# A change to a kernel

A Trainium2 kernel in raw Bass. Each change is traced through the code before it is run; then its result is given, and at the end why.

## The inputs

From the reference program:

~~~python
D_MODEL = 1024
BATCH = 1
SEQ = 256
DEPTH = 2
DEC_BATCH = 8
DEC_SEQ = 4
PAST_LEN = 1024
PAGE_SIZE = 128
HEAD_DIM = 64
MIX_W = D_MODEL
CONV_CH = MIX_W // 4
CONV_WIDTH = 31
ATTN_GROUPS = ((128, 1), (512, 4), (2048, 16))
HEADS_PER_GROUP = (MIX_W - CONV_CH) // 2 // HEAD_DIM // len(ATTN_GROUPS)
ATTN_HEADS = HEADS_PER_GROUP * len(ATTN_GROUPS)
ATTN_W = ATTN_HEADS * HEAD_DIM
ATTN_SCALE = HEAD_DIM ** -0.5
RWKV_HEADS = (MIX_W - CONV_CH - ATTN_W) // HEAD_DIM
RWKV_W = RWKV_HEADS * HEAD_DIM
LORA_DECAY = 64
LORA_AAA = 64
LORA_GATE = 128
LNX_EPS = 64e-5
ROPE_THETA = 10000.0
MEM_TOKENS = 256
XATTN_HEADS = 4
XATTN_HEAD_DIM = D_MODEL // XATTN_HEADS
D_FF = 2816
NORM_EPS = 1e-6
A_COLS = 2 * CONV_CH
B_COLS = 3 * ATTN_W
C_COLS = 3 * RWKV_W + LORA_DECAY + LORA_AAA + LORA_GATE
IN_COLS = A_COLS + B_COLS + C_COLS
F32 = jnp.float32
kernel_name = 'hymba_conv_dilated_rwkv7_macaron_step'
~~~

The reference program's inputs, by name, type and shape:

~~~text
x_prompt: float32 [1, 256, 1024]
x_sample: float32 [8, 4, 1024]
cache_conv: float32 [2, 8, 30, 256]
cache_win1_k: float32 [2, 8, 128, 2, 64]
cache_win1_v: float32 [2, 8, 128, 2, 64]
cache_win2_k: float32 [2, 8, 512, 2, 64]
cache_win2_v: float32 [2, 8, 512, 2, 64]
cache_win3_k: float32 [2, 8, 1024, 2, 64]
cache_win3_v: float32 [2, 8, 1024, 2, 64]
state_shift: float32 [2, 8, 1408]
state_wkv: float32 [2, 8, 6, 64, 64]
cache_mem_k: float32 [2, 8, 256, 4, 256]
cache_mem_v: float32 [2, 8, 256, 4, 256]
mem_prompt: float32 [1, 256, 1024]
ffn1_norm: float32 [2, 1024]
ffn1_w_gate: float32 [2, 1024, 2816]
ffn1_w_up: float32 [2, 1024, 2816]
ffn1_w_down: float32 [2, 2816, 1024]
mix_norm: float32 [2, 1024]
w_in: float32 [2, 1024, 3072]
w_out: float32 [2, 1024, 1024]
conv_w: float32 [2, 31, 256]
conv_b: float32 [2, 256]
conv_ln_g: float32 [2, 256]
conv_ln_b: float32 [2, 256]
rwkv_shift_mix: float32 [2, 1408]
rwkv_w0: float32 [2, 384]
rwkv_w_up: float32 [2, 64, 384]
rwkv_a0: float32 [2, 384]
rwkv_a_up: float32 [2, 64, 384]
rwkv_g_up: float32 [2, 128, 384]
rwkv_k_k: float32 [2, 384]
rwkv_k_a: float32 [2, 384]
rwkv_r_k: float32 [2, 6, 64]
rwkv_lnx_g: float32 [2, 384]
rwkv_lnx_b: float32 [2, 384]
xattn_norm: float32 [2, 1024]
mem_norm: float32 [2, 1024]
xattn_w_q: float32 [2, 1024, 1024]
xattn_w_kv: float32 [2, 1024, 2048]
xattn_w_o: float32 [2, 1024, 1024]
ffn2_norm: float32 [2, 1024]
ffn2_w_gate: float32 [2, 1024, 2816]
ffn2_w_up: float32 [2, 1024, 2816]
ffn2_w_down: float32 [2, 2816, 1024]
final_norm: float32 [1024]
~~~

## The kernel

This version passes the check below. Parts that the changes do not touch are left out, as marked.

~~~python
from contextlib import ExitStack
import numpy as np
import concourse.bass as bass
from concourse import mybir
F32 = mybir.dt.float32
F32R = mybir.dt.float32r
ALU = mybir.AluOpType
ACT = mybir.ActivationFunctionType
AX_X = mybir.AxisListType.X
P = 128
DEPTH, D_MODEL, D_FF = 2, 1024, 2816
TP, DEC_BATCH, DEC_SEQ = 256, 8, 4
TS = DEC_BATCH * DEC_SEQ
T = TP + TS
PAST_LEN = 1024
MEM = 256
KT = D_MODEL // P
# ... lines 18 to 22 left out
G = len(GROUPS)
CACHED = tuple(min(w, PAST_LEN) for w, _ in GROUPS)
# ... lines 25 to 32 left out
K_SEQ = tuple(reversed(range(KT)))
# ... lines 34 to 37 left out
IN_BANKS = tuple((n + 4) % 7 for n in range(7))
# ... lines 39 to 41 left out
NC_TILES = 11
IN_TILES = 24
IN_SEQ = (10, 11, 12, 13, 14, 15, *range(10), *range(16, IN_TILES))
SLAB = 2048
NSLOT = 4
MEMK_EARLY = 5
K_SLABS, V_EARLY = 4, 1
COPY_BEHIND = tuple(("ffn1", _n) for _n in (4, 9, 14)) + tuple(("ffn2", _n) for _n in (3, 8, 13))
EARLY = KT // 2
PRESUM = {"ffn1": KT - 1, "mix": EARLY, "xattn": KT - 1, "ffn2": KT - 1}
# ... lines 52 to 55 left out
STAGES = (("ffn1", 33), ("in", 12), ("wink", 4), ("winv", 4), ("out", 4), ("q", 4), ("kv", 8),
          ("memk", 8), ("memv", 8), ("o", 4), ("ffn2", 33))
UNIT = SLAB // 2
NW = 3
VALUE_ORDER = (4, 5, 0, 1, 2, 3, 6, 7)
CACHES = ("wink", "winv", "memk", "memv")
def read_whole(name, i):
    return name in CACHES or (name == "kv" and i < K_SLABS)
ORDER = [(_name, _i) for _name, _n in STAGES for _i in range(_n)]
ORDER.remove(("out", 0))
ORDER.insert(ORDER.index(("wink", 0)), ("out", 0))
_first = ORDER.index(("in", 0))
ORDER[_first:_first + IN_TILES // 2] = [("in", _t // 2) for _t in IN_SEQ[::2]]
for _i, _next in ((3, ("wink", 0)), (2, ("wink", 2)), (1, ("winv", 0)), (0, ("out", 2))):
    ORDER.remove(("kv", _i))
    ORDER.insert(ORDER.index(_next), ("kv", _i))
for _i in range(V_EARLY):
    ORDER.remove(("kv", K_SLABS + _i))
    ORDER.insert(ORDER.index(("q", 0)), ("kv", K_SLABS + _i))
# ... lines 75 to 82 stand in the diff
ORDER += PARKED
SLAB_AT = {key: n for n, key in enumerate(ORDER)}
UNITS, NUNIT, UNIT_OF_SLAB = {}, 0, {}
for _n, (_name, _i) in enumerate(ORDER):
    if not read_whole(_name, _i):
# ... lines 88 to 90 left out
def value_unit(i):
    return UNIT_OF_SLAB[SLAB_AT["kv", K_SLABS + i // 2]] + i % 2
SLAB_OF_UNIT = {u + half: (n, half) for n, u in UNIT_OF_SLAB.items() for half in range(2)}
RUN_ENDS = (UNITS["out"], UNITS["o"], NUNIT)
EXTRA = UNITS["out"] + NW
# ... lines 96 to 102 left out
for _name, _n in (("ffn1", 8), ("mix", 8), ("xattn", 8), ("mem", 8), ("ffn2", 8), ("final", 8), ("conv_w", 2 * TAPS),
                  ("conv_b", 2), ("conv_g", 2), ("conv_beta", 2), ("shift", NC_TILES), ("w0", J), ("a0", J),
# ... lines 105 to 109 left out
for _name, _n in (("ident", P), ("ones", P), ("heads", P), ("turn", P), ("cos", T), ("sin", T), ("mask", 2 * G * TP),
                  ("mask_s", G * (P + TS)), ("ident64", HD), ("level1", 2 * HD), ("levels", len(LEVELS) * HD), ("strict", P), ("upper", P),
# ... lines 112 to 114 left out
def constants():
# ... lines 116 to 120 left out
    put("ident", np.eye(P))
# ... lines 122 to 155 left out
    put("ident64", blocks(np.eye(P)))
# ... lines 157 to 176 left out
    def done(self, ins, name=None):
        if ins is not self.last:
            n = 1 + self.left_out
            self.n += n
            ins.then_inc(self.sem, n)
            self.last, self.left_out = ins, 0
        if name is not None and self.recording:
            assert self.at.setdefault(name, self.n) == self.n, name
        return ins
# ... lines 186 to 197 left out
    def value(self, l, name):
        return l * self.total + (self.total + (self.known.get(name, 1) if self.known else 1))
# ... lines 200 to 203 left out
def program(nc, x_in, mem_in, stream, small, consts, conv_hist, wkv_in, copies, outs, known=None):
    (y_out, conv_out, kv_out, shift_out, wkv_p_out, wkv_s_out, memk_out, memv_out) = outs
    known = known or {}
    with ExitStack() as ctx:
# ... lines 208 to 211 left out
        banks8 = ctx.enter_context(nc.psum_tensor("bank", [P, 8, 512], F32))
        bank = [banks8[:, i, :] for i in range(8)]
        slots = sb("slots", [P, NSLOT, SLAB])
# ... lines 215 to 221 left out
        w_hi = ctx.enter_context(nc.sbuf_tensor("w_hi", [P, NW, UNIT], F32R))
        w_lo = ctx.enter_context(nc.sbuf_tensor("w_lo", [P, NW, UNIT], F32R))
# ... lines 224 to 236 left out
        def c(name, n, rows=P, at=0):
            return con[0:rows, CON[name] + at:CON[name] + at + n]
        ident, ones, heads = c("ident", P), c("ones", P), c("heads", P)
# ... lines 240 to 270 left out
        qx = take(KT, T)
        xq_lo = over("xq_lo", top[0], KT, T)
        pxT = take(4, 2, TP)
# ... lines 274 to 276 left out
        xstat = take(4, 9)
        top[0] = EXTRA_AT - KT * MEM - 24
# ... lines 279 to 285 stand in the diff
        qz_own = qz.rearrange("p k (b c) -> p k b c", b=DEC_BATCH)[:, :, :, 0:DEC_SEQ]
        hm_lo = over("hm_lo", top[0], KT, MEM)
# ... lines 288 to 291 left out
        pz = qx.rearrange("p k t -> p (k t)")[:, 0:2 * DEC_BATCH * 132].rearrange("p (k c) -> p k c", k=2)
# ... lines 293 to 295 left out
        xs = take(NC_TILES, T)
        qkv = take(3 * G, T)
# ... lines 298 to 317 left out
        k2 = xs[:, C_K:C_K + J, :]
# ... lines 319 to 326 left out
        blocks1 = [xs[:, 0:8, :].rearrange("p c t -> p (c t)")[:, i * HC:(i + 1) * HC] for i in range(6)]
# ... lines 328 to 346 left out
        vtok_s = tok[:, 2, :].rearrange("p (g d) -> p g d", g=G)
        sp_ = take(2, G * TP)
# ... lines 349 to 354 stand in the diff
        top[0] = astat_at
        astat = take(4, 6)
# ... lines 357 to 370 left out
        tensor_done, vector_done, scalar_done = sem("tensor_done"), sem("vector_done"), sem("scalar_done")
# ... lines 372 to 385 left out
        parked_landed = [sem(f"parked_landed{i}") for i in range(len(PARKED))]
        stored = sem("stored")
        copied = sem("copied")
        TL, VL, SL, PL = (Line(s, known.get(n)) for s, n in ((tensor_done, "t"), (vector_done, "v"), (scalar_done, "s"),
                                                             (pool_done, "p")))
        store_known = known.get("stores", {})
        stores = {}
        def store_value(l, name):
            return l * (16 * NSTORE) + 16 * store_known.get(name, 1)
        block = ctx.enter_context(nc.Block())
        @block.sync
        def _(sp):
            first, gains = CON["turn"], PAR["conv_w"]
            sp.dma_start(slots[:, 0, 0:UNIT], stream[0, 0, :, 0:UNIT]).then_inc(unit_landed, 16)
            sp.dma_start(par_all[:, 0, 0:gains], small[:, 0, 0:gains]).then_inc(par_landed, 16)
            sp.dma_start(x[:, 0:EARLY], x_in[:, 0:EARLY]).then_inc(x_landed[0], 16)
            sp.wait_ge(unit_landed, 16)
            sp.dma_start(x[:, EARLY:], x_in[:, EARLY:]).then_inc(x_landed[1], 16)
            sp.dma_start(slots[:, 0, UNIT:], stream[0, 0, :, UNIT:]).then_inc(slab_landed[0], 16)
            sp.wait_ge(x_landed[0], 16)
            sp.dma_start(con[:, 0:first], consts[:, 0:first]).then_inc(start_landed, 16)
            flat = stream.rearrange("l n p c -> (l n) p c")
            for l in range(DEPTH):
                for n in range(0 if l else 1, NSLAB):
                    held = n - NSLOT if n >= NSLOT else n + NSLOT * (ROUNDS - (n >= REST))
                    line, name = (VL, ("lo", UNIT_OF_SLAB[held] + 1)) if held in UNIT_OF_SLAB else (TL, ("slab", held))
                    sp.wait_ge(line.sem, line.value(l, name) if n >= NSLOT else line.value_before(l, name))
                    sp.dma_start(slots[:, n % NSLOT, :], stream[l, n]).then_inc(slab_landed[n % NSLOT], 16)
                    if l == 0 and n == NSLOT + 4:
                        sp.dma_start(con[:, first:], consts[:, first:]).then_inc(con_landed, 16)
# ... lines 416 to 425 stand in the diff
                        sp.dma_start(dst[l], src[l]).then_inc(copied, 16)
            per = KT // Y_PARTS
            for part in range(Y_PARTS):
                k = slice(part * per, (part + 1) * per)
                sp.wait_ge(vector_done, VL.value(DEPTH - 1, ("final", "h", k.stop - 1)))
                sp.dma_start(y_out[:, k], h[:, k]).then_inc(y_stored, 16)
            sp.wait_ge(copied, 16 * 6 * DEPTH)
            sp.wait_ge(y_stored, 16 * Y_PARTS)
        @block.gpsimd
        def _(pool):
            n_stores = [0]
            def store(dst, src, name):
                pool.dma_start(dst, src).then_inc(stored, 16)
# ... lines 439 to 449 left out
            for l in range(DEPTH):
# ... lines 451 to 497 left out
                PL.done(nc.gpsimd.memset(qbd, 0.0), "q_clear")
                pool.wait_ge(vector_done, VL.value(l, "shift_out"))
                store(shift_out[l], shift_o, "shift")
                pool.wait_ge(vector_done, VL.value(l, "roped"))
                pool.wait_ge(scalar_done, SL.value(l, ("in", IN_TILES - 1)))
                store(kv_out[l], qkv[:, G:3 * G, :], "kv")
# ... lines 504 to 507 left out
                pool.wait_ge(stored, store_value(l, "wkv_s"))
                pool.wait_ge(vector_done, VL.value(l, "rwkv_out"))
# ... lines 510 to 513 left out
                pool.wait_ge(scalar_done, SL.value(l, ("kx", K_SEQ[-1])))
# ... lines 515 to 521 left out
            pool.wait_ge(stored, 16 * NSTORE * DEPTH)
# ... lines 523 to 556 left out
        def _(pe):
# ... lines 558 to 563 left out
            for l in range(DEPTH):
# ... lines 565 to 575 left out
                def split(u, k):
                    pe.wait_ge(vector_done, VL.value(l, ("lo", u)) if u >= EARLY_UNITS else VL.value(l - 1, ("next", "lo", u)))
                    return tuple(w.rearrange("p (k c) -> p k c", k=k) for w in w_halves(l, u))
# ... lines 579 to 638 left out
                def columns(tag, first, tiles, src, src_name, banks, reader, waits_at=0, part=range(KT)):
# ... lines 640 to 713 left out
                def pair(ct, kind, banks):
# ... lines 715 to 789 left out
                def right_sides(ct):
                    claim(6, (SL, ("r", ct)))
                    pe.wait_ge(scalar_done, SL.value(l, ("tok", ct, 2)))
                    pe.wait_ge(vector_done, VL.value(l, ("pair", ct, 2, 1)))
                    if ct:
                        pe.wait_ge(vector_done, VL.value(l, ("state", 0)))
                    for j in range(J):
# ... lines 797 to 799 left out
                        for hh in range(2):
                            i = mm(o[:, hh * HD:(hh + 1) * HD], lak[:, hh, j * P:(j + 1) * P],
                                   toks[ct][:, 2, j * P + hh * HD:j * P + (hh + 1) * HD], start=ct == 0, stop=True,
                                   skip_group_check=True)
# ... lines 804 to 813 left out
                def outputs_and_state(ct):
# ... lines 815 to 818 left out
                    pe.wait_ge(vector_done, VL.value(l, ("pair", ct, 4, 1)))
# ... lines 820 to 986 left out
                for j in range(J):
                    o = bank[6][0:TS, j * P:(j + 1) * P]
                    mm(o, tmp_s[:, j * TS:(j + 1) * TS], ident, start=True, stop=False, skip_group_check=True)
                    for hh in range(2):
                        i = mm(o[:, hh * HD:(hh + 1) * HD], sm[TS:2 * TS, hh, 2, j * TS:(j + 1) * TS],
                               uv2[TS:2 * TS, j * P + hh * HD:j * P + (hh + 1) * HD], start=False, stop=True,
                               skip_group_check=True)
# ... lines 994 to 1007 left out
                for j in range(J):
                    for hh in range(2):
                        s_ = slice(j * P + hh * HD, j * P + (hh + 1) * HD)
                        oo = state_reads(1)[hh * HD:(hh + 1) * HD, j * DEC_BATCH:(j + 1) * DEC_BATCH]
                        i = mm(oo, uv2[0:2 * TS, s_], bt(sm[0:2 * TS, hh, 3, j * TS:(j + 1) * TS]), start=False, stop=True,
                               skip_group_check=True)
# ... lines 1014 to 1062 left out
                def scores(u):
# ... lines 1064 to 1066 left out
                    for g in range(G):
# ... lines 1068 to 1071 left out
                        i = mm(bank[b][:, o:o + n], qkv[r_, g, qt * P:(qt + 1) * P], qkv[r_, G + g, 0:n], start=True, stop=True)
                        if (qt == 1 and g == 1) or g == 2:
                            TL.done(i, ("scores", u, int(g == 2)))
                def turn_probs(u):
                    hh, qt = divmod(u, 2)
                    for kt in range(qt + 1):
                        claim(4 + kt, (SL, ("pT", u, kt)))
                        pe.wait_ge(vector_done, VL.value(l, ("probs", u)))
                        for g in range(G):
                            i = nc.tensor.transpose(bank[4 + kt][:, g * P:(g + 1) * P],
                                                    sp_[:, u % 2, g * (qt + 1) * P + kt * P:g * (qt + 1) * P + (kt + 1) * P], ident)
                        TL.done(i, ("pT", u, kt))
                def apply_probs(u):
# ... lines 1085 to 1087 left out
                    for g in range(G):
                        for kt in range(qt + 1):
                            pe.wait_ge(scalar_done, SL.value(l, ("pT", u, kt)))
                            i = mm(bank[b][hh * HD:(hh + 1) * HD, g * P:(g + 1) * P], vtok[:, kt, g, hh * HD:(hh + 1) * HD],
# ... lines 1092 to 1097 stand in the diff
                        pe.wait_ge(vector_done, VL.value(l, "q_rows"))
# ... lines 1099 to 1115 stand in the diff
                scores(1)
                conv_spread()
                ln_spread()
# ... lines 1119 to 1130 left out
                apply_probs(1)
                keys_on(2)
                cache_scores(3)
# ... lines 1134 to 1139 stand in the diff
                keys_on(5)
                claim(3, (SL, "psT"))
                claim(4, (SL, "psn"))
                pe.wait_ge(vector_done, VL.value(l, "s_probs"))
                for g in range(G):
                    o = g * (P + TS)
                    i = nc.tensor.transpose(bank[3][:, g * 64:(g + 1) * 64], ss[0:64, o:o + P], ident[0:64, 0:64])
                TL.done(i, "psT")
                for g in range(G):
                    o = g * (P + TS)
                    i = nc.tensor.transpose(bank[4][0:TS, g * 64:(g + 1) * 64], ss[0:64, o + P:o + P + TS], ident[0:64, 0:64])
                TL.done(i, "psn")
                claim(5, (SL, "s_out"))
                pe.wait_ge(scalar_done, SL.value(l, "psn"))
                for g in range(G):
                    mm(bank[5][0:64, g * P:(g + 1) * P], psn[0:TS, g, :], vtok_s[0:TS, g, :], start=g == 0, stop=False,
                       skip_group_check=True)
                pe.wait_ge(scalar_done, SL.value(l, "psT"))
                for pair_ in range(4):
# ... lines 1159 to 1167 stand in the diff
                other_tiles = (0, 1, *range(2 + G, KT))
                def out_part(t, tiles):
# ... lines 1170 to 1175 left out
                for t in range(NW):
                    claim(t, (VL, ("x_out", t)))
                for t in range(2):
                    out_part(t, other_tiles)
# ... lines 1180 to 1186 stand in the diff
                pe.wait_ge(vector_done, VL.value(l, "attn_lo"))
                for t in range(NW):
                    i = out_part(t, attn_tiles)
                    TL.done(i, ("unit", UNITS["out"] + t))
                    TL.done(i, ("out", "cols", t))
                columns("out", UNITS["out"], range(NW, KT), (h_hi, h_lo), lambda k: (VL, "attn_lo"), range(7),
# ... lines 1193 to 1211 left out
                sum_squares("xattn", squares=sqx)
                for n in range(V_EARLY):
                    values(n)
                columns("q", UNITS["q"], range(KT), (xq_hi, xq_lo), lambda k: (VL, ("xattn", "x_lo", k)), range(7),
                        lambda t: (VL, ("qx", t)))
                def sample_scores(b_):
                    if b_ == 0:
                        claim(4, (SL, ("xexp", 8)))
                    w = arrived(SLAB_AT["memk", b_]).rearrange("p (d m) -> p d m", d=KT)
                    for half in range(2):
                        for hd in range(4):
                            dt = 2 * hd + half
                            i = mm(bank[4][hd * 32:(hd + 1) * 32, 0:MEM], qz[:, dt, b_ * 32:(b_ + 1) * 32], w[:, dt, :],
                                   start=b_ == 0 and half == 0, stop=b_ == DEC_BATCH - 1 and half == 1, skip_group_check=True)
                    TL.done(i, ("slab", SLAB_AT["memk", b_]))
                    if b_ == DEC_BATCH - 1:
                        TL.done(i, ("xs", 8))
                pe.wait_ge(scalar_done, SL.value(l, ("kx", K_SEQ[-1])))
                for u in range(8):
                    hd, qt = divmod(u, 2)
                    if qt == 0:
                        claim(hd, (SL, ("xexp", u + 1)))
                    pe.wait_ge(vector_done, VL.value(l, ("qx", 2 * hd + 1)))
                    for dt in range(2):
                        i = mm(bank[hd][:, qt * MEM:(qt + 1) * MEM], qx[:, 2 * hd + dt, qt * P:(qt + 1) * P], kx[:, 2 * hd + dt, :],
                               start=dt == 0, stop=dt == 1)
                    TL.done(i, ("xs", u))
                sample_scores(0)
                sample_scores(1)
# ... lines 1241 to 1248 stand in the diff
                    pe.wait_ge(vector_done, VL.value(l, ("xprobs", unit_head(u))))
                    for kt in range(2):
                        i = nc.tensor.transpose(bank[b][:, kt * P:(kt + 1) * P], px[:, u, kt * P:(kt + 1) * P], ident)
                    TL.done(i, ("xpT", u))
                def prompt_half(hd, half):
                    if half == 0:
                        claim(hd, (VL, ("ox_lo", hd)))
                        pe.wait_ge(scalar_done, SL.value(l, ("xpT", 2 * hd + 1)))
                        if hd == 0:
                            pe.wait_ge(scalar_done, SL.value(l, ("vx", 7)))
                    dt = 2 * hd + half
                    for kt in range(2):
                        i = mm(bank[hd][:, half * TP:(half + 1) * TP], vx[:, kt, dt * P:(dt + 1) * P], pxT[:, hd, kt, :],
                               start=kt == 0, stop=kt == 1)
                    if half:
                        TL.done(i, ("ox", hd))
                def prompt_out(hd):
                    for half in range(2):
                        prompt_half(hd, half)
                def sample_values(batches):
                    for b_ in batches:
                        if b_ == VALUE_ORDER[0]:
                            claim(5, (SL, "oxs"))
                            pe.wait_ge(scalar_done, SL.value(l, ("xpT", 8)))
                        w = arrived(SLAB_AT["memv", b_]).rearrange("p (k c) -> p k c", k=2)
                        for kt in range(2):
                            for hd in range(4):
                                i = mm(bank[5][hd * 32:(hd + 1) * 32, 0:256], pz[:, kt, b_ * P + hd * 32:b_ * P + (hd + 1) * 32],
                                       w[:, kt, hd * 256:(hd + 1) * 256], start=b_ == VALUE_ORDER[0] and kt == 0,
                                       stop=b_ == VALUE_ORDER[-1] and kt == 1, skip_group_check=True)
                        TL.done(i, ("slab", SLAB_AT["memv", b_]))
                    if batches[-1] == VALUE_ORDER[-1]:
                        TL.done(i, "oxs")
# ... lines 1282 to 1297 stand in the diff
                for d in range(2):
                    i = nc.tensor.transpose(bank[4][:, d * P:(d + 1) * P], oxs[:, d * P:(d + 1) * P], ident)
                TL.done(i, "oxsT")
                prompt_half(3, 1)
# ... lines 1302 to 1310 left out
            TL.done(i, ("final", "ss"))
        @block.scalar
        def _(act):
# ... lines 1314 to 1317 left out
            def copy(out, in_, name=None):
                return SL.done(nc.scalar.copy(out, in_), name)
# ... lines 1320 to 1322 left out
            def next_layer(l):
                at = min(l + 1, DEPTH - 1)
                def unit(u):
# ... lines 1326 to 1328 left out
                    if l >= 0:
                        act.wait_ge(*landed(l + 1, SLAB_OF_UNIT[u][0]))
                        act.wait_ge(tensor_done, TL.value(l, ("unit", NUNIT + u - NW)))
# ... lines 1332 to 1344 left out
            for l in range(DEPTH):
                SL.begin_layer()
                def split(u):
                    if u is None:
                        return
                    act.wait_ge(*landed(l, SLAB_OF_UNIT[u][0]))
                    if u >= NW and u != EXTRA:
                        act.wait_ge(tensor_done, TL.value(l, ("unit", unit_before(u))))
                    elif l and u < NW:
                        act.wait_ge(tensor_done, TL.value(l - 1, ("unit", NUNIT + u - NW)))
                    copy(w_halves(l, u)[0], raw_unit(u), ("hi", u))
                def square(tag, src, n, k, out=sq):
                    SL.done(fn(out[:, k, 0:n], src[:, k, 0:n], ACT.Square), (tag, "sq", k))
                def root(tag, rs_, n):
                    SL.done(fn(warm, con[:, CON["ones"]:CON["ones"] + 1], ACT.Sqrt))
                    act.wait_ge(tensor_done, TL.value(l, (tag, "ss")))
# ... lines 1361 to 1417 left out
                    square("mix", x, T, k)
                split(UNITS["in"] + NW - 1)
# ... lines 1420 to 1430 stand in the diff
                act.wait_ge(vector_done, VL.value(l, "halves"))
                act.wait_ge(vector_done, VL.value(l, ("raw", 0)))
# ... lines 1433 to 1440 stand in the diff
                    if t < NC_TILES:
                        copy(f_p[:, t, 1:], bank[b][:, 0:TP])
                        copy(f_s[:, t, :, 1:], bt(bank[b][:, TP:T]))
                        SL.done(fn(xs[:, t, :], bank[b][:, 0:T], ACT.Copy, scale=keep_own[:, t:t + 1]), ("in", t))
                    else:
                        copy(qkv[:, t - 15, :], bank[b][:, 0:T], ("in", t))
# ... lines 1447 to 1449 left out
                act.wait_ge(vector_done, VL.value(l, ("xs", C_G)))
                SL.done(fn(tmp[:, 1, :], xs[:, C_G, :], ACT.Tanh, scale=0.5), "g_tanh")
                SL.done(fn(tmp[0:64, 0, :], xs[0:64, C_LO, :], ACT.Tanh), "lo_tanh")
# ... lines 1453 to 1466 left out
                act.wait_ge(vector_done, VL.value(l, ("xs", C_K + J - 1)))
                if l == 0:
                    act.wait_ge(mem_stored, 16)
                for j in range(J):
                    SL.done(fn(w_c[:, j, :], xs[:, C_K + j, :], ACT.Square, scale=par_all[:, l, PAR["k_k"] + j:PAR["k_k"] + j + 1]),
# ... lines 1472 to 1568 left out
                def keys_out(t):
                    act.wait_ge(tensor_done, TL.value(l, ("k", "cols", t)))
# ... lines 1571 to 1598 left out
                def select(batches):
                    for b_ in batches:
                        own = con[0:2 * TS, CON["s_batch"] + b_:CON["s_batch"] + b_ + 1]
                        SL.done(fn(uvsel[0:2 * TS, b_, :], uv2[0:2 * TS], ACT.Copy, scale=own), ("sel", b_))
# ... lines 1603 to 1630 left out
                def turned(u):
                    for kt in range(u % 2 + 1):
                        act.wait_ge(tensor_done, TL.value(l, ("pT", u, kt)))
                        copy(spT[:, u % 2, :, kt, :], bank[4 + kt][:, 0:G * P].rearrange("p (g c) -> p g c", g=G), ("pT", u, kt))
# ... lines 1635 to 1650 left out
                act.wait_ge(vector_done, VL.value(l, "rwkv_out"))
# ... lines 1652 to 1655 left out
                turned(1)
                attended(1)
# ... lines 1658 to 1663 stand in the diff
                SL.done(fn(ss[0:64], ss[0:64], ACT.Exp, scale=ATTN_SCALE, bias=astat[0:64, 1, 4:5],
                           accum_out=astat[0:64, 2, 4:5]), ("exp", 4))
# ... lines 1666 to 1676 left out
                act.wait_ge(scalar_done, SL.value(l, ("attn", 3)))
                copy(h_hi[:, 2:2 + G, 0:TP], h[:, 2:2 + G, 0:TP], "attn_hi_p")
# ... lines 1679 to 1685 stand in the diff
                    r_ = slice(hh * HD, (hh + 1) * HD)
                    o6 = bank[6][r_, 0:G * 64].rearrange("p (g e d h t) -> p g e d h t", g=G, e=2, d=4, h=2)
# ... lines 1688 to 1697 left out
                act.wait_ge(stored, store_value(l, "wkv_s"))
                for k in range(KT):
                    out_done(k)
                    gained_hi(l, "xattn", k, "xattn", xq_hi)
                    square("xattn", x, T, k, sqx)
# ... lines 1703 to 1705 left out
                root("xattn", rs, T)
# ... lines 1707 to 1717 left out
                def xexp(u):
                    src = bank[u // 2][:, (u % 2) * MEM:(u % 2 + 1) * MEM] if u < 8 else bank[u - 4][:, 0:MEM]
                    act.wait_ge(vector_done, VL.value(l, ("xnmax", unit_head(u))))
                    SL.done(fn(px[:, u, :], src, ACT.Exp, scale=X_SCALE, bias=xstat[:, 1, u:u + 1],
                               accum_out=xstat[:, 2, u:u + 1]), ("xexp", u))
                for u in range(8):
                    xexp(u)
                split(next_unit(UNITS["q"] + KT - 1))
                for n in range(V_EARLY, 4):
# ... lines 1727 to 1733 stand in the diff
                         ("xpT", u))
                def sample_probs_T():
                    act.wait_ge(vector_done, VL.value(l, "pz_clear"))
                    act.wait_ge(tensor_done, TL.value(l, ("xpT", 8)))
                    for kt in range(2):
                        src = bank[6][:, kt * P:(kt + 1) * P].rearrange("p (h b t) -> p h b t", h=4, b=DEC_BATCH)
                        copy(pz_own[:, kt], src, ("xpT", 8) if kt else None)
                def prompt_out(hd):
                    act.wait_ge(tensor_done, TL.value(l, ("ox", hd)))
                    copy(ox_hi[:, 2 * hd:2 * hd + 2, 0:TP], bank[hd][:, :].rearrange("p (a c) -> p a c", a=2), ("ox", hd))
# ... lines 1744 to 1758 stand in the diff
                copy(sample_out(ox_hi), head_columns(), "oxs_hi")
                prompt_out(3)
                split(UNITS["o"] + NW - 1)
# ... lines 1762 to 1768 left out
                act.wait_ge(stored, store_value(l, "memv"))
# ... lines 1770 to 1778 left out
        def _(dve):
# ... lines 1780 to 1805 left out
            for l in range(DEPTH):
# ... lines 1807 to 1815 left out
                def split(u):
                    if u is not None:
                        dve.wait_ge(scalar_done, SL.value(l, ("hi", u)))
                        hi, lo_ = w_halves(l, u)
                        low(lo_, raw_unit(u), hi, ("lo", u))
# ... lines 1821 to 1904 left out
                D(ts(keep_own, par[:, PAR["shift"]:PAR["shift"] + NC_TILES], -1.0, 1.0, ALU.mult, ALU.add))
                D(ts(half_ka, par[:, PAR["k_a"]:PAR["k_a"] + J], 0.5, None, ALU.mult))
                D(ts(rest_ka, par[:, PAR["k_a"]:PAR["k_a"] + J], -0.5, 1.0, ALU.mult, ALU.add))
# ... lines 1908 to 1915 stand in the diff
                     .rearrange("p (c b) -> p c b", b=DEC_BATCH)))
                D(nc.vector.memset(up[:, :, 0:HIST], 0.0))
                settle()
                def shifted(t):
                    dve.wait_ge(scalar_done, SL.value(l, ("in", t)))
                    D(stt(xs[:, t, 0:TP], f_p[:, t, 0:TP], pr("shift", t), xs[:, t, 0:TP], ALU.mult, ALU.add))
                    own = bt(xs[:, t, TP:T])
                    D(stt(own, f_s[:, t, :, 0:DEC_SEQ], pr("shift", t), own, ALU.mult, ALU.add), ("xs", t))
                def gate_in(ch):
                    n = 2 + 2 * ch
                    dve.wait_ge(tensor_done, TL.value(l, ("in", "cols", n)))
                    D(tt(gates[:, ch, :], bank[IN_BANKS[n]][:, 0:T], rs[:], ALU.mult), ("raw", n))
                def gated_unit(ch):
# ... lines 1929 to 1931 left out
                    settle()
                    if ch == 0:
# ... lines 1934 to 1946 stand in the diff
                D(tt(qkv[:, 0, :], bank[IN_BANKS[RAW - 1]][:, 0:T], rs[:], ALU.mult), ("raw", RAW - 1))
                split(UNITS["in"] + NW + 5)
                shifted(t)
# ... lines 1950 to 1980 left out
                def keys():
                    for j in range(J):
                        dve.wait_ge(tensor_done, TL.value(l, ("kk_spread", j)))
                        D(stt(kk[:, j, :], xs[:, C_K + j, :], pr("k_k", j), bank[SPREAD_BANKS[j]][:, 0:T], ALU.mult, ALU.mult),
# ... lines 1985 to 1988 left out
                def bonus():
                    settle()
                    for j in range(J):
                        D(stt(oT[:, j, :], xs[:, C_R + j, :], pr("r_k", j), k2[:, j, :], ALU.mult, ALU.mult), ("rkr", j))
# ... lines 1993 to 2000 left out
                def receptances():
                    D(tt(r_p, xs[:, C_R:C_R + J, :], w_c, ALU.mult), "k_and_r")
# ... lines 2003 to 2005 left out
                def gate():
                    dve.wait_ge(scalar_done, SL.value(l, "g_tanh"))
                    D(ts(xs[:, C_G, :], tmp[:, 1, :], 0.5, 0.5, ALU.mult, ALU.add), "lo_gate")
# ... lines 2009 to 2012 left out
                def pair(ct, kind, banks):
                    for hh in range(2):
                        src = j3(bank[banks[hh]][:, 0:J * P])
                        dve.wait_ge(tensor_done, TL.value(l, ("pair", ct, kind, hh)))
                        D(tt(j3((lak, lrb, lrk)[kind - 2][:, hh]), src, b3(c("strict" if kind == 2 else "upper", P)), ALU.mult),
                          ("pair", ct, kind, hh))
# ... lines 2019 to 2225 left out
                def masked(u):
                    qt = u % 2
                    b = (2 * u) % 4
                    if u >= 2:
                        dve.wait_ge(tensor_done, TL.value(l, ("pT", u - 2, (u - 2) % 2)))
# ... lines 2231 to 2257 left out
                for pair_ in range(2):
                    masked(2 * pair_)
                    if pair_ == 0:
                        next_states(1)
                    if pair_:
# ... lines 2263 to 2265 left out
                    masked(2 * pair_ + 1)
                    if pair_ == 0:
                        ln_scaled(1)
                    softmax_out(2 * pair_, unit(2 * pair_), ("probs", 2 * pair_))
                    if pair_ == 0:
                        norms()
                        next_states(2)
                    softmax_out(2 * pair_ + 1, unit(2 * pair_ + 1), ("probs", 2 * pair_ + 1))
                    if pair_ == 0:
                        mixed()
                dve.wait_ge(tensor_done, TL.value(l, "s_scores"))
                D(tt(ss[0:64], bank[1][0:64, 0:G * (P + TS)], c("mask_s", G * (P + TS), rows=64), ALU.add), "s_scores")
                softmax_in(4, ss[0:64], 64)
                softmax_out(4, ss[0:64], "s_probs", 64)
                dve.wait_ge(scalar_done, SL.value(l, "attn_hi_p"))
                low(h_lo[:, 2:2 + G, 0:TP], h[:, 2:2 + G, 0:TP], h_hi[:, 2:2 + G, 0:TP])
                for u in range(2):
                    split(UNITS["out"] + NW - 1 + u)
                dve.wait_ge(scalar_done, SL.value(l, "attn_hi"))
                low(h_lo[:, 2:2 + G, TP:T], h[:, 2:2 + G, TP:T], h_hi[:, 2:2 + G, TP:T], "attn_lo")
                for t in range(KT):
                    dve.wait_ge(tensor_done, TL.value(l, ("out", "cols", t)))
# ... lines 2288 to 2290 left out
                    gained_lo(l, "xattn", t, "xattn", l, xq_hi, xq_lo, "x_lo")
# ... lines 2292 to 2294 left out
                dve.wait_ge(scalar_done, SL.value(l, ("xattn", "rms")))
# ... lines 2296 to 2298 left out
                for t in range(KT):
                    dve.wait_ge(tensor_done, TL.value(l, ("q", "cols", t)))
                    if t == 0:
                        settle()
                    D(tt(qx[:, t, :], bank[t % 7][:, 0:T], rs[:], ALU.mult))
                    if t == 0:
                        dve.wait_ge(pool_done, PL.value(l, "qz_clear"))
                    D(tt(qz_own[:, t], bt(bank[t % 7][:, TP:T]), bt(rs[:, TP:T]), ALU.mult), ("qx", t))
# ... lines 2307 to 2312 left out
                def row_max(hd):
                    src, u = two_units(hd)
                    dve.wait_ge(tensor_done, TL.value(l, ("xs", u.stop - 1)))
                    D(nc.vector.tensor_reduce(xstat[:, 0, u], src, AX_X, ALU.max))
                    settle()
                    D(ts(xstat[:, 1, u], xstat[:, 0, u], -X_SCALE, None, ALU.mult), ("xnmax", hd))
                def weigh(hd):
                    src, u = two_units(hd)
                    n = u.stop - u.start
                    dve.wait_ge(scalar_done, SL.value(l, ("xexp", u.stop - 1)))
                    D(nc.vector.reciprocal(xstat[:, 3, u], xstat[:, 2, u]))
                    settle()
                    D(tt(px[:, u, :], px[:, u, :], xstat[:, 3, u].unsqueeze(2).to_broadcast([P, n, MEM]), ALU.mult), ("xprobs", hd))
                for hd in range(4):
                    row_max(hd)
                    if hd:
                        weigh(hd - 1)
                dve.wait_ge(tensor_done, TL.value(l, ("xs", 7)))
                D(nc.vector.memset(pz, 0.0), "pz_clear")
                weigh(3)
                split(next_unit(UNITS["q"] + KT - 1))
# ... lines 2334 to 2350 stand in the diff
                split(UNITS["o"] + NW - 1)
                for t in range(KT):
                    dve.wait_ge(tensor_done, TL.value(l, ("o", "cols", t)))
# ... lines 2354 to 2364 left out
def pack_columns(w, width=P):
    n, m = w.shape[1] // 256, 256 // width
    return w.reshape(KT, P, n, m, width).transpose(2, 1, 3, 0, 4).reshape(n, P, SLAB)
def pack_down(w):
    return w.reshape(FT, P, 2, 512).transpose(2, 0, 1, 3).reshape(FT // 2, 4, P, 512).transpose(0, 2, 1, 3).reshape(-1, P, SLAB)
# ... lines 2370 to 2379 left out
def pad(a):
    return np.concatenate([a, np.zeros(a.shape[:-1] + (SLAB - a.shape[-1],), a.dtype)], -1)
def pack_layer(i, l):
    k, v = ([i[f"cache_win{g}_{n}"][l] for g in (1, 2, 3)] for n in "kv")
    B = DEC_BATCH
# ... lines 2385 to 2390 left out
    memk = i["cache_mem_k"][l].reshape(B, MEM, KT, P).transpose(0, 3, 2, 1).reshape(B, P, SLAB)
    memv = i["cache_mem_v"][l].reshape(B, 2, P, D_MODEL).transpose(0, 2, 1, 3).reshape(B, P, SLAB)
    parts = {"ffn1": pack_ffn(i, l, "ffn1"), "in": pack_columns(i["w_in"][l][:, in_order()]), "wink": pad(kc), "winv": pad(vc),
             "out": pack_columns(i["w_out"][l]), "q": pack_columns(i["xattn_w_q"][l]), "kv": np.concatenate([
                 pack_columns(i["xattn_w_kv"][l][:, :D_MODEL]), pack_columns(i["xattn_w_kv"][l][:, D_MODEL:], 256)], 0),
             "memk": memk, "memv": memv, "o": pack_columns(i["xattn_w_o"][l]), "ffn2": pack_ffn(i, l, "ffn2")}
    return np.stack([parts[name][n] for name, n in ORDER])
def pack_small(i, l):
    c0 = in_order()[:NC_TILES * P] - 1664
    def cols(v):
        return v.reshape(-1, P).T
    lora = np.concatenate([np.concatenate([i["rwkv_w_up"][l], i["rwkv_a_up"][l]], 0), i["rwkv_g_up"][l]], 1)
    parts = [cols(i["ffn1_norm"][l]), cols(i["mix_norm"][l]), cols(i["xattn_norm"][l]), cols(i["mem_norm"][l]),
             cols(i["ffn2_norm"][l]), cols(i["final_norm"]), i["conv_w"][l].reshape(TAPS, 2, P).transpose(2, 1, 0).reshape(P, -1),
             cols(i["conv_b"][l]), cols(i["conv_ln_g"][l]), cols(i["conv_ln_b"][l]), cols(i["rwkv_shift_mix"][l][c0]),
             cols(i["rwkv_w0"][l]), cols(i["rwkv_a0"][l]), cols(i["rwkv_k_k"][l]), cols(i["rwkv_k_a"][l]),
             cols(i["rwkv_r_k"][l].reshape(-1)), cols(i["rwkv_lnx_g"][l]), cols(i["rwkv_lnx_b"][l]),
# ... lines 2408 to 2412 left out
def pack(inputs):
# ... lines 2414 to 2424 left out
    for g in (1, 2, 3):
        for n in "kv":
            arrays[f"win{g}{n}"] = i[f"cache_win{g}_{n}"].reshape(DEPTH, DEC_BATCH, -1)
    return {k: np.ascontiguousarray(v) for k, v in arrays.items()}
SHAPES_OUT = {
    "y": (P, KT, T), "conv": (DEPTH, P, 2, HIST + DEC_BATCH * HIST), "kv": (DEPTH, P, 2 * G, T),
    "shift": (DEPTH, P, NC_TILES, 1 + DEC_BATCH), "wkv_p": (DEPTH, P, J * P), "wkv_s": (DEPTH, P, J, DEC_BATCH, HD),
# ... lines 2432 to 2444 left out
def unpack(r):
    B, L = DEC_BATCH, DEPTH
    y = r["out_y"].transpose(2, 1, 0).reshape(T, D_MODEL)
    conv = r["out_conv"].transpose(0, 3, 2, 1).reshape(L, HIST + B * HIST, 256)
    kv = r["out_kv"].reshape(L, 2, HD, 2, G, T).transpose(3, 4, 0, 5, 1, 2)
    shift = r["out_shift"].transpose(0, 3, 2, 1).reshape(L, 1 + B, NC_TILES * P)
# ... lines 2451 to 2467 left out
    memv = r["out_memv"].transpose(0, 2, 1, 3).reshape(L, 1, MEM, 4, 256)
# ... lines 2469 to 2472 left out
    return tuple(np.ascontiguousarray(a) for a in out)
# ... lines 2474 to 2482 left out
~~~

## The check

Each version is built for the chip and then run in the instruction-level simulator with its race detector on. The run must end, and the outputs must be finite and agree with the reference within bounds. A version can fail by a data race, a semaphore race, a deadlock, NaN or inf, wrong values, a read of memory that it has not written, or a refusal by the build. The simulator fills memory that was never written with NaN and refuses most reads of bytes that still belong to an earlier tile. The race detector takes semaphore waits and drains, with what follows from them, as order. Queue order serves between TensorE's matmuls and transposes, except in the row-tile case below; on another engine it does not order a compute instruction's write after an earlier compute instruction's read, whatever the distance. It also counts as data races, when nothing orders them, two engines on one PSUM bank and 32-partition quadrant, reads included; two matmuls from different row tiles of one tiling mode into one bank and quadrant; and two Pool instructions in which different Q7 cores both read or both write the same 16 partitions, the cores being counted from each operand's start partition. A wait on an engine's compute instruction covers its earlier compute instructions. Most reads of SBUF or PSUM bytes last written under another tensor's name are refused, padding included.

## Change 1, to the kernel above

~~~diff
--- before.py
+++ after.py
@@ -75,8 +75,8 @@
 for _i in range(MEMK_EARLY):
     ORDER.remove(("memk", _i))
     ORDER.insert(ORDER.index(("kv", 5)) if _i < 2 else ORDER.index(("kv", 3 + _i)) + 1, ("memk", _i))
-PARKED = tuple(("memv", _i) for _i in range(4))
-PARKED_BEHIND = {("kv", 5): (0, 1, 2), ("kv", 7): (3,)}
+PARKED = tuple(("memv", _i) for _i in range(4)) + (("kv", 0),)
+PARKED_BEHIND = {("winv", 3): (4,), ("q", 1): (1, 2), ("q", 2): (0,), ("kv", 7): (3,)}
 for _key in PARKED:
     ORDER.remove(_key)
 NSLAB = len(ORDER)
@@ -279,7 +279,8 @@
         kx = take(KT, MEM)
         kx_start, astat_at = top[0] - KT * MEM, top[0]
         h_flat, sq_flat = h_mem.rearrange("p a k t -> p (a k t)"), sqx.rearrange("p k t -> p (k t)")
-        parked = (sq_flat[:, 0:SLAB], h_flat[:, 0:SLAB], h_flat[:, SLAB:2 * SLAB], kx.rearrange("p k t -> p (k t)"))
+        parked = (sq_flat[:, 0:SLAB], h_flat[:, 0:SLAB], h_flat[:, SLAB:2 * SLAB], kx.rearrange("p k t -> p (k t)"),
+                  pxT.rearrange("p a b c -> p (a b c)"))
         w_more = tuple(over(name, EXTRA_AT + i * UNIT, UNIT)[:] for i, name in enumerate(("w_more_hi", "w_more_lo")))
         top[0] = EXTRA_AT
         qz = take(KT, DEC_BATCH * 36)
@@ -349,6 +350,7 @@
         spT = take(2, G, 2, P)
         qbd = h_free[:, J + 1, 0:G * 64].rearrange("p (g c) -> p g c", g=G)
         ss = take(G * (P + TS))
+        s_high = ss[:, 0:G * P].rearrange("p (g k) -> p g k", g=G)
         psn = take(G, 64)
         s_out = take(G * P)
         assert top[0] <= kx_start
@@ -416,10 +418,13 @@
                         sp.dma_start(par_all[:, :, gains:], small[:, :, gains:]).then_inc(con_landed, 16)
                         sp.dma_start(par_all[:, 1:, 0:gains], small[:, 1:, 0:gains]).then_inc(con_landed, 16)
                     for i in PARKED_BEHIND.get(ORDER[n], ()):
-                        reader = (("xattn", "ss"), ("q", "cols", KT - 1), ("q", "cols", KT - 1), ("xs", 7))[i]
+                        reader = (("xattn", "ss"), ("out", "cols", KT - 1), ("out", "cols", KT - 1), ("xs", 7), ("pT", 3, 1))[i]
                         sp.wait_ge(tensor_done, TL.value(l, reader))
                         if i == 3:
                             sp.wait_ge(stored, store_value(l, "memk"))
+                        if i == 4:
+                            sp.wait_ge(vector_done, VL.value(l, "rwkv_out"))
+                            sp.wait_ge(stored, store_value(l, "shift"))
                         sp.dma_start(parked[i], stream[l, NSLAB + i]).then_inc(parked_landed[i], 16)
                     if ORDER[n] in COPY_BEHIND:
                         src, dst = copies[COPY_BEHIND.index(ORDER[n])]
@@ -1092,6 +1097,8 @@
                                    spT[:, u % 2, g, kt, :], start=kt == 0, stop=kt == qt)
                     TL.done(i, ("attn", u))
                 chunk_group = (0, 1, 1, 1, 1, 2, 2)
+                def strip(pair, ch, e):
+                    return 32 * (e + 2 * ((pair * 7 + ch) % 2))
                 def cache_scores(pair):
                     if pair == 0:
                         claim(1, (VL, "s_scores"))
@@ -1099,17 +1106,24 @@
                     w = arrived(SLAB_AT["wink", pair])
                     for ch, g in enumerate(chunk_group):
                         for e in range(2):
-                            i = mm(bank[1][e * 32:(e + 1) * 32, g * (P + TS):g * (P + TS) + P],
+                            s0 = strip(pair, ch, e)
+                            i = mm(bank[1][s0:s0 + 32, g * (P + TS):g * (P + TS) + P],
                                    q_rows[:, e, pair * 224 + ch * 32:pair * 224 + (ch + 1) * 32],
-                                   w[:, e * 896 + ch * P:e * 896 + (ch + 1) * P], start=pair == 0 and ch == 0, stop=pair == 3,
+                                   w[:, e * 896 + ch * P:e * 896 + (ch + 1) * P], start=pair == 0 and ch < 2, stop=pair == 3,
                                    skip_group_check=True)
                     TL.done(i, ("slab", SLAB_AT["wink", pair]))
                     if pair == 3:
+                        TL.done(i, "s_upper")
                         for g in range(G):
                             o = g * (P + TS) + P
-                            i = mm(bank[1][0:64, o:o + TS], qbd[:, g, :], qkv[:, G + g, TP:T], start=False, stop=True,
-                                   skip_group_check=True)
-                        TL.done(i, "s_scores")
+                            mm(bank[1][0:64, o:o + TS], qbd[:, g, :], qkv[:, G + g, TP:T], start=False, stop=True,
+                               skip_group_check=True)
+                def scores_folded():
+                    pe.wait_ge(scalar_done, SL.value(l, "s_upper"))
+                    for g in range(G):
+                        i = mm(bank[1][0:64, g * (P + TS):g * (P + TS) + P], c("ident64", 64)[64:P], s_high[64:P, g, :],
+                               start=False, stop=True, skip_group_check=True)
+                    TL.done(i, "s_scores")
                 pe.wait_ge(vector_done, VL.value(l, "roped"))
                 scores(0)
                 next_states(1)
@@ -1134,6 +1148,7 @@
                 keys_on(4)
                 turn_probs(2)
                 apply_probs(2)
+                scores_folded()
                 keys_on(3)
                 turn_probs(3)
                 apply_probs(3)
@@ -1159,9 +1174,11 @@
                     w = arrived(SLAB_AT["winv", pair_])
                     for ch, g in enumerate(chunk_group):
                         for e in range(2):
-                            i = mm(bank[5][e * 32:(e + 1) * 32, g * P:(g + 1) * P],
+                            s0 = strip(pair_, ch, e)
+                            i = mm(bank[5][s0:s0 + 32, g * P:(g + 1) * P],
                                    p_rows[:, e, pair_ * 224 + ch * 32:pair_ * 224 + (ch + 1) * 32],
-                                   w[:, e * 896 + ch * P:e * 896 + (ch + 1) * P], start=False, stop=pair_ == 3, skip_group_check=True)
+                                   w[:, e * 896 + ch * P:e * 896 + (ch + 1) * P], start=pair_ == 0 and ch == 1,
+                                   stop=pair_ == 3, skip_group_check=True)
                     TL.done(i, ("slab", SLAB_AT["winv", pair_]))
                 TL.done(i, "s_out")
                 attn_tiles = range(2, 2 + G)
@@ -1180,7 +1197,8 @@
                 claim(6, (SL, "s_attn"))
                 pe.wait_ge(scalar_done, SL.value(l, "s_out"))
                 for g in range(G):
-                    i = nc.tensor.transpose(bank[6][:, g * 64:(g + 1) * 64], s_out[0:64, g * P:(g + 1) * P], ident[0:64, 0:64])
+                    i = mm(bank[6][:, g * 64:(g + 1) * 64], s_out[:, g * P:(g + 1) * P], c("ident64", 64), start=g == 0, stop=g == G - 1,
+                           skip_group_check=True)
                 TL.done(i, "s_attn")
                 out_part(2, other_tiles)
                 keys_on(KT)
@@ -1241,8 +1259,6 @@
                 for n in range(V_EARLY, 4):
                     values(n)
                     sample_scores(n + 1)
-                for b_ in range(MEMK_EARLY, DEC_BATCH):
-                    sample_scores(b_)
                 def probs_T(u):
                     b = (6, 7)[u % 2]
                     claim(b, (SL, ("xpT", u)))
@@ -1282,16 +1298,18 @@
                 for u in range(4):
                     probs_T(u)
                 prompt_out(0)
-                probs_T(8)
+                sample_scores(5)
                 for u in (4, 5):
                     probs_T(u)
+                sample_scores(6)
+                sample_scores(7)
                 prompt_out(1)
-                sample_values(VALUE_ORDER[0:2])
                 for u in (6, 7):
                     probs_T(u)
-                sample_values(VALUE_ORDER[2:6])
-                prompt_out(2)
-                sample_values(VALUE_ORDER[6:])
+                prompt_half(2, 0)
+                probs_T(8)
+                prompt_half(2, 1)
+                sample_values(VALUE_ORDER)
                 prompt_half(3, 0)
                 claim(4, (VL, "oxs_lo"))
                 pe.wait_ge(scalar_done, SL.value(l, "oxs"))
@@ -1420,11 +1438,11 @@
                 root("mix", rs, T)
                 split(UNITS["in"] + NW)
                 for k in range(KT):
-                    if k in (2, 5):
-                        split(UNITS["in"] + NW + 1 + (k == 5))
+                    if k in (2, 5, 6):
+                        split(UNITS["in"] + NW + 1 + (2, 5, 6).index(k))
                     act.wait_ge(vector_done, VL.value(l, ("mix", "h", k)))
                     copy(h_hi[:, k, :], h[:, k, :], ("mix", "h_hi", k))
-                split(UNITS["in"] + NW + 3)
+                split(UNITS["in"] + NW + 4)
                 for ch in range(2):
                     act.wait_ge(vector_done, VL.value(l, ("raw", 2 + 2 * ch)))
                     SL.done(fn(gates[:, ch, :], gates[:, ch, :], ACT.Tanh, scale=0.5), ("in", 12 + 2 * ch))
@@ -1433,8 +1451,7 @@
                 t = IN_SEQ[0]
                 SL.done(fn(xs[:, t, 0:TP], f_p[:, t, 1:], ACT.Copy, scale=keep_own[:, t:t + 1]))
                 SL.done(fn(bt(xs[:, t, TP:T]), f_s[:, t, :, 1:], ACT.Copy, scale=keep_own[:, t:t + 1]), ("in", t))
-                for n in (NW + 4, NW + 5):
-                    split(UNITS["in"] + n)
+                split(UNITS["in"] + NW + 5)
                 def project(n):
                     t, b = IN_SEQ[n], IN_BANKS[n % 7] if n < FIRST_LATE else LATE_BANKS[n % 2]
                     act.wait_ge(tensor_done, TL.value(l, ("in", "cols", n)))
@@ -1658,6 +1675,8 @@
                 probs(3)
                 keys_out(3)
                 turned(2)
+                act.wait_ge(tensor_done, TL.value(l, "s_upper"))
+                copy(s_high[64:P], bank[1][64:P, 0:G * (P + TS)].rearrange("p (g k) -> p g k", g=G)[:, :, 0:P], "s_upper")
                 attended(2)
                 turned(3)
                 act.wait_ge(vector_done, VL.value(l, ("nmax", 4)))
@@ -1679,7 +1698,7 @@
                 keys_out(2)
                 split(UNITS["out"] + NW - 1)
                 act.wait_ge(tensor_done, TL.value(l, "s_out"))
-                copy(s_out[0:64], bank[5][0:64, 0:G * P], "s_out")
+                copy(s_out, bank[5][:, 0:G * P], "s_out")
                 split(UNITS["out"] + NW)
                 act.wait_ge(tensor_done, TL.value(l, "s_attn"))
                 for hh in range(2):
@@ -1727,7 +1746,6 @@
                     split(next_unit(value_unit(2 * n)))
                     values_out(n)
                     split(next_unit(value_unit(2 * n + 1)))
-                xexp(8)
                 def probs_T(u):
                     act.wait_ge(tensor_done, TL.value(l, ("xpT", u)))
                     copy(pxT[:, u // 2, :, (u % 2) * P:(u % 2 + 1) * P], bank[6 + u % 2][:, 0:2 * P].rearrange("p (k c) -> p k c", k=2),
@@ -1744,15 +1762,16 @@
                 for u in range(4):
                     probs_T(u)
                 prompt_out(0)
-                sample_probs_T()
                 for u in (4, 5):
                     probs_T(u)
+                xexp(8)
                 prompt_out(1)
                 for u in (6, 7):
                     probs_T(u)
+                sample_probs_T()
+                prompt_out(2)
                 for u in range(2):
                     split(UNITS["o"] + u)
-                prompt_out(2)
                 act.wait_ge(tensor_done, TL.value(l, "oxs"))
                 copy(oxs, bank[5][:, 0:256], "oxs")
                 act.wait_ge(tensor_done, TL.value(l, "oxsT"))
@@ -1908,8 +1927,8 @@
                 D(ts(halves, par[:, PAR["w0"]:PAR["w0"] + 2 * J], 0.5, None, ALU.mult), "halves")
                 split(UNITS["in"] + NW - 1)
                 def between(k):
-                    if k in (0, 2, 5):
-                        split(UNITS["in"] + NW + (0, 2, 5).index(k))
+                    if k in (0, 2, 5, 7):
+                        split(UNITS["in"] + NW + (0, 2, 5, 7).index(k))
                 normalise("mix", x, h, rs, T, (h_hi, h_lo), between)
                 D(nc.vector.memset(f_p[:, :, 0:1], 0.0))
                 D(cp(f_s[:, :, :, 0], par[:, PAR["state_shift"]:PAR["state_shift"] + NC_TILES * 8]
@@ -1934,13 +1953,12 @@
                         dve.wait_ge(layer_landed, 16 * l + 16)
                     D(stt(up[:, ch, HIST:], gates[:, ch, 0:TP], 0.5, bank[b][:, 0:TP], ALU.mult, ALU.mult))
                     D(stt(us4[:, ch, :, HIST:], bt(gates[:, ch, TP:T]), 0.5, bt(bank[b][:, TP:T]), ALU.mult, ALU.mult), ("glu", ch))
-                split(UNITS["in"] + NW + 3)
+                split(UNITS["in"] + NW + 4)
                 for ch in range(2):
                     gate_in(ch)
                 t = IN_SEQ[0]
                 D(tt(f_p[:, t, 1:], bank[IN_BANKS[0]][:, 0:TP], rs[:, 0:TP], ALU.mult))
                 D(tt(f_s[:, t, :, 1:], bt(bank[IN_BANKS[0]][:, TP:T]), bt(rs[:, TP:T]), ALU.mult), ("raw", 0))
-                split(UNITS["in"] + NW + 4)
                 for ch in range(2):
                     gated_unit(ch)
                 dve.wait_ge(tensor_done, TL.value(l, ("in", "cols", RAW - 1)))
@@ -2334,17 +2352,17 @@
                 for n in range(V_EARLY, 4):
                     split(next_unit(value_unit(2 * n)))
                     split(next_unit(value_unit(2 * n + 1)))
-                row_max(4)
-                weigh(4)
                 def prompt_lo(d):
                     dve.wait_ge(scalar_done, SL.value(l, ("ox", d)))
                     low(ox_lo[:, 2 * d:2 * d + 2, 0:TP], bank[d][:, :].rearrange("p (a c) -> p a c", a=2),
                         ox_hi[:, 2 * d:2 * d + 2, 0:TP], ("ox_lo", d))
                 prompt_lo(0)
+                row_max(4)
+                weigh(4)
                 prompt_lo(1)
+                prompt_lo(2)
                 for u in range(2):
                     split(UNITS["o"] + u)
-                prompt_lo(2)
                 dve.wait_ge(scalar_done, SL.value(l, "oxs_hi"))
                 low(sample_out(ox_lo), head_columns(), sample_out(ox_hi), "oxs_lo")
                 prompt_lo(3)
~~~

### Trace

1. Hunks in order:
 - `PARKED` gains `("kv", 0)`, and `PARKED_BEHIND` is rekeyed.
 - `parked` gains a fifth buffer, `pxT`.
 - `s_high` is a view of `ss`.
 - SP: new readers, and for i == 4 waits on `rwkv_out` and on `stored` at `shift`.
 - `cache_scores` uses four strips of bank 1; new `s_upper` and `scores_folded`.
 - The `winv` matmuls use four strips of bank 5.
 - The turn into bank 6 becomes a matmul with `ident64`.
 - The sample score, prob and value calls move on PE, ACT and DVE.
 - The splits of the `in` units move on ACT and DVE.

2. Strips of bank 1. `32 * (e + 2 * ((pair * 7 + ch) % 2))` for pair 0 gives ch 0 partitions 0 and 32, ch 1 gives 64 and 96, ch 6 gives 0 and 32. For pair 3, (21+0)%2 = 1, so ch 0 goes to 64 and 96. `start=pair == 0 and ch < 2` clears each of the four quadrants once, before anything is stored in it. The Trainium skill puts the zero region at bank times quadrants, so the later columns overwrite first and then add. The upper half gets g 1, 1, 2 in pair 0 and g 0, 1, 1, 2 in pair 1, so every column read from it is written.

3. Does the ACT copy of the upper half collide with PE? `TL.done(i, "s_upper")` sits on the last strip matmul. The `qbd` matmuls that follow write `bank[1][0:64]`, quadrants 0 and 1, while ACT reads `bank[1][64:P]`, quadrants 2 and 3. Different quadrants may be accessed together. `scores_folded` waits on SL `s_upper`, and DVE waits on TL `s_scores`. The copy takes only columns 0:P of each group, so the unwritten 32 columns of the upper half are not read. `done` skips a second increment for one instruction, so the two names share a value.

4. `scores_folded` has lhsT `ident64[64:P]` (64 by 64) and rhs `s_high[64:P, g]`, both starting at partition 64. If `blocks` stacks the diagonal blocks, as its use suggests, this adds upper row r to lower row r. DVE writes only `ss[0:64]`, later. No conflict appears.

5. Bank 5. `psn` matmuls start at g == 0 on rows 0:64. For pair 0, ch 0 goes to 0 and 32 with start false; ch 1 goes to 64 and 96 with start true. These quadrants are fresh, and the start is the first write there. Pair 1 ch 0 gives g 0 in the upper rows, so all 384 columns are written. ACT copies 128 rows into `s_out`, and the matmul with `ident64` gives `s_out[n] + s_out[64+n]` turned. `start=g == 0` clears once and the rest overwrites. This closes.

6. Splits of the `in` units. On ACT, NW+1, NW+2 and NW+3 come at k = 2, 5, 6, then NW+4, then NW+5 after the raw tile. On DVE, NW to NW+3 come at 0, 2, 5, 7, then NW+4, and NW+5 after `gated_unit`. Both sides keep rising order, with each `lo` after its `hi`.

7. Cross attention order. PE: u 0..3, head 0, samples 5, u 4, 5, samples 6, 7, head 1, u 6, 7, half (2,0), u 8, half (2,1), values. `xexp(8)` on ACT needs DVE `xnmax 4`, which needs TL `xs 8`. DVE reaches `row_max(4)` after `prompt_lo(0)`, which needs only head 0. ACT waits there after u 4, 5, while PE needs at that point `ox_lo 1`-type claims of earlier users and `xpT`. No circle: `probs_T(8)` on PE needs `weigh(4)`, which follows ACT `xexp(8)`, which precedes ACT `prompt_out(1)`. The claim of bank 6 for u 8 needs copy u 6, issued by ACT before `sample_probs_T`.

8. Slab order. SP behind `winv 3` waits for TL `("pT", 3, 1)`. The printed PE code before `turn_probs(3)` takes no slab later than `winv 3`. Behind `q 1` the wait is `out cols 7`; every out slab precedes it. No hang shows. Whether the hidden readers of `h_mem` all precede `out cols 7` lies in left-out lines.

9. `pxT` as parking place. The slab `kv 0` is read whole, so it is a fp32 operand under the name `pxT`, and ACT writes `pxT` again only after TL `xpT 0`. `xq_lo` is laid at the same `top[0]`; the place of the last key tile relative to its first write is in left-out lines.

10. The new store wait. SP executes `sp.wait_ge(stored, store_value(l, "shift"))`. Pool does `store(shift_out[l], shift_o, "shift")`, then waits on `roped` and on SL `in`, then `store(kv_out[l], ..., "kv")`. Every store adds 16 to the one semaphore `stored`. These Pool lines are contiguous and hold no wait on `stored` between the two stores. Let shift's value be 16s. With s−1 earlier stores landed, the count is 16(s−1). Shift and kv are then in flight together, and 8 increments of each already reach 16s.

11. Does anything order shift's completion before kv's issue? `roped` and `("in", 23)` are compute events that say nothing about the shift DMA. The Trainium skill's DMA page states that two DMAs in flight on one semaphore let a wait pass before the first has landed, and that placing both on one queue does not order them. By then SP has waited for `pT 3,1`, which itself follows `roped`, so kv can indeed be in flight. The printed passing wait on `wkv_s` differs: Pool also waits on `stored` for it. The value for shift has no such stop in the printed span. The wait can therefore be met by different increments.

12. If `pxT` overlaps `qkv`, the kv store would also be unprotected by this wait; the layout lines are left out. The certain fault on the printed lines is the intermediate count on `stored`. It is met at layer 0, behind `winv 3`. Bank strips, folding and reordering hold up. The forecast is a semaphore race, with a data race through the reused buffers the next candidate.

Verdict before the run: it fails with a semaphore race (chance of passing: 25 in 100).

### Result

The version failed with a semaphore race.

~~~text
SemaphoreRace: SP (I-195) waits for semaphore $126 stored >= 64, which can be met by Pool (I-780) (incremented it to 16), Pool (I-781) (incremented it to 32), Pool (I-782) (incremented it to 48), Pool (I-787) (incremented it to 64) and also by Pool (I-787) (incremented it to 64), Pool (I-790) (incremented it to 80), Pool (I-792) (incremented it to 96), Pool (I-794) (incremented it to 112): on hardware the wait may pass after either.
~~~

## Trying a fix

Steps 10 and 11 found it: 64 is the shift store's value, and I-787 through I-794 could supply it without I-780 to I-782. SP can wait for a count at which Pool stops. Pool itself waits for `wkv_s` before its later stores, and that count includes the shift store.

~~~diff
--- before.py
+++ after.py
@@ -425,5 +425,5 @@
                         if i == 4:
                             sp.wait_ge(vector_done, VL.value(l, "rwkv_out"))
-                            sp.wait_ge(stored, store_value(l, "shift"))
+                            sp.wait_ge(stored, store_value(l, "wkv_s"))
                         sp.dma_start(parked[i], stream[l, NSLAB + i]).then_inc(parked_landed[i], 16)
                     if ORDER[n] in COPY_BEHIND:
~~~

Every store up to `wkv_s` is counted, and the later ones follow Pool's own wait for that value, so no other set of increments can meet the wait. It also covers the kv store. The new risk is a circle if the `wkv_s` store needs a slab behind `winv 3`; SP already waits for `rwkv_out`, which makes this unlikely. A data race on the bytes of `pxT` or `h_mem`, hidden by left-out layout lines, weighs more. Chance of passing: 73 in 100.

The patched version read memory that it had not written, or went out of bounds.

~~~text
RuntimeError: Attempt to read data for sbuf tensor arena (id: 24) accessed memory that's potentially conflicting with
  - xq_lo_57 (line 217, 
~~~

### A second try, on top of the first

The semaphore race no longer shows; a fault it hid does. The message, cut after the name, reports a read through `arena` of bytes tied to `xq_lo`. `xq_lo` and `pxT` both start at one `top[0]`; `xq_lo` holds 8 * 288 = 2304 columns, so it covers all 2048 of `pxT`. DVE writes `xq_lo` in `gained_lo` as the `out` columns finish, and the slab `("kv", 0)` is likely still wanted then for the last key tile. The fifth entry of `parked` set this off. Making DVE wait for that tile could close a circle. The slab therefore returns to the slots. There `("q", 0)`, four slabs later, reloads its slot only after its last read, which also holds back the DMAs into `h_mem`.

~~~diff
--- before.py
+++ after.py
@@ -76,6 +76,6 @@
     ORDER.remove(("memk", _i))
     ORDER.insert(ORDER.index(("kv", 5)) if _i < 2 else ORDER.index(("kv", 3 + _i)) + 1, ("memk", _i))
-PARKED = tuple(("memv", _i) for _i in range(4)) + (("kv", 0),)
-PARKED_BEHIND = {("winv", 3): (4,), ("q", 1): (1, 2), ("q", 2): (0,), ("kv", 7): (3,)}
+PARKED = tuple(("memv", _i) for _i in range(4))
+PARKED_BEHIND = {("q", 1): (1, 2), ("q", 2): (0,), ("kv", 7): (3,)}
 for _key in PARKED:
     ORDER.remove(_key)
@@ -280,6 +280,5 @@
         kx_start, astat_at = top[0] - KT * MEM, top[0]
         h_flat, sq_flat = h_mem.rearrange("p a k t -> p (a k t)"), sqx.rearrange("p k t -> p (k t)")
-        parked = (sq_flat[:, 0:SLAB], h_flat[:, 0:SLAB], h_flat[:, SLAB:2 * SLAB], kx.rearrange("p k t -> p (k t)"),
-                  pxT.rearrange("p a b c -> p (a b c)"))
+        parked = (sq_flat[:, 0:SLAB], h_flat[:, 0:SLAB], h_flat[:, SLAB:2 * SLAB], kx.rearrange("p k t -> p (k t)"))
         w_more = tuple(over(name, EXTRA_AT + i * UNIT, UNIT)[:] for i, name in enumerate(("w_more_hi", "w_more_lo")))
         top[0] = EXTRA_AT
@@ -419,11 +418,8 @@
                         sp.dma_start(par_all[:, 1:, 0:gains], small[:, 1:, 0:gains]).then_inc(con_landed, 16)
                     for i in PARKED_BEHIND.get(ORDER[n], ()):
-                        reader = (("xattn", "ss"), ("out", "cols", KT - 1), ("out", "cols", KT - 1), ("xs", 7), ("pT", 3, 1))[i]
+                        reader = (("xattn", "ss"), ("out", "cols", KT - 1), ("out", "cols", KT - 1), ("xs", 7))[i]
                         sp.wait_ge(tensor_done, TL.value(l, reader))
                         if i == 3:
                             sp.wait_ge(stored, store_value(l, "memk"))
-                        if i == 4:
-                            sp.wait_ge(vector_done, VL.value(l, "rwkv_out"))
-                            sp.wait_ge(stored, store_value(l, "wkv_s"))
                         sp.dma_start(parked[i], stream[l, NSLAB + i]).then_inc(parked_landed[i], 16)
                     if ORDER[n] in COPY_BEHIND:
~~~

`pxT` now receives only what ACT copies into it, as in the passing kernel, so the slab can no longer be lost under `xq_lo`. The slab count and order are again those of the passing kernel, and the disputed store wait has no user left. The strips, the folding, the other parked slabs and the later sample scores stay. A left-out reader of `h_mem` after `out` column 7, or a circle in the new cross attention order, remains the main risk. Chance of passing: 76 in 100.

The patched version passed the check.

The pass confirms that `("kv", 0)` in the slots removes both faults; no chip ran it. It cures them, but gives up the fifth parked slab; the other hunks passed only together. That its last key tile is read after `xq_lo` is written was a guess at left-out lines. The first patch alone never passed: its run stopped at the refused read, and the last patch removes its wait, so the pass does not test SP's wait for the count at `wkv_s`.

## Why change 1 failed

With several DMAs in flight on one semaphore, an intermediate count does not tell which landed. An increment that the wait does not count is safe only when it is ordered after the wait, or after the increments that the wait counted. That an intermediate count proves nothing is stated on the Trainium skill's DMA page, and the message shows two sets that meet the wait. The kv store had neither order; for a wait on `wkv_s`, the later stores have the second, because Pool stops there too.

A chip can therefore pass the wait early. If `shift_o` lies under `pxT`, which left-out lines decide, the slab could corrupt the shift output (not run).

The second rule: a parked buffer must stay untouched until its last reader is done, under whatever name it is written. The waits on `("pT", 3, 1)`, `rwkv_out` and `stored` guard only what came before the load. No printed wait holds DVE's write of `xq_lo` behind the last read of the slab. Before the change the slab stood in `slots`, whose next load waits for its release.

The trace in hindsight. The forecast was right. Steps 10 and 11 decided it. The case in step 10 with the earlier stores already landed is narrower than the message, whose second set leaves three of them out and adds stores later than kv.

Step 9 came close to the second fault: it saw that `xq_lo` is laid at the same `top[0]` and left open whether the last key tile is read before the first write there. The second run makes a late read likely, but the line that reads is left out.

Steps 4, 8, 9 and 12 rest partly on left-out lines. The patched version keeps the strips, the fold and the reordering of steps 2 to 7, and passes. The doubt about `h_mem` in step 8 is settled for the patched version alone: there the load of `("q", 0)` waits for the release of `("kv", 0)`, and that order was absent while the slab was parked.

To carry over. When a change adds a wait for a mid-stream value of a semaphore shared by several DMAs, check that every increment which the wait does not count is ordered after the wait or after the increments that it counts. A wait of the issuing engine for that value before its next DMA on the semaphore, like Pool's for `wkv_s`, is one way to give that order. When it also parks data in a borrowed buffer, check the buffer's next writer, under every name laid over it, against the last reader.
